# A change to a kernel

A Trainium2 kernel in Tile. Each change is traced through the code before it is run; then its result is given, and at the end why.

## The inputs

From the reference program:

~~~python
D_MODEL = 1024
BATCH = 1
SEQ = 512
DEPTH = 1
ATTN_HEADS = D_MODEL // 256
ATTN_HEAD_DIM = 64
ATTN_V_DIM = 2 * ATTN_HEAD_DIM
ATTN_QK_WIDTH = ATTN_HEADS * 2 * ATTN_HEAD_DIM
ATTN_V_WIDTH = ATTN_HEADS * ATTN_V_DIM
Q_BLOCK = 128
NEG_INF = -1e30
REL_BUCKETS = 32
REL_MAX_DISTANCE = 128
SSM_GROUP_CH = 16
SSM_WIDTH = D_MODEL // 2
SSM_GROUPS = SSM_WIDTH // SSM_GROUP_CH
SSM_STATE = 64
SSM_DT_MIN = 1e-3
SSM_DT_MAX = 1e-1
SSM_EIG_MAX_RE = -1e-4
N_BRANCHES = 2
SPLIT_Q = ATTN_QK_WIDTH
SPLIT_K = SPLIT_Q + ATTN_QK_WIDTH
SPLIT_V = SPLIT_K + ATTN_V_WIDTH
SPLIT_U = SPLIT_V + SSM_WIDTH
IN_WIDTH = SPLIT_U + N_BRANCHES * D_MODEL
MOE_GROUPS = 4
MOE_EXPERTS_PER_GROUP = 8
MOE_EXPERTS = MOE_GROUPS * MOE_EXPERTS_PER_GROUP
MOE_TOP_K = 2
MOE_D_FF = D_MODEL // 2
MOE_BLOCK = 256
NORM_EPS = 1e-6
SUBLN_EPS = 1e-5
kernel_name = 'hybrid_diffattn_s5_hiermoe_block'
~~~

The reference program's inputs, by name, type and shape:

~~~text
x: float32 [1, 512, 1024]
c: float32 [1, 1024]
w_ada: float32 [1, 1024, 6144]
b_ada: float32 [1, 6144]
norm1_g: float32 [1, 1024]
w_in: float32 [1, 1024, 4096]
rel_bias: float32 [32, 4]
lambda_q1: float32 [1, 64]
lambda_k1: float32 [1, 64]
lambda_q2: float32 [1, 64]
lambda_k2: float32 [1, 64]
subln_g: float32 [1, 128]
ssm_lambda_re: float32 [1, 32, 64]
ssm_lambda_im: float32 [1, 32, 64]
ssm_log_step: float32 [1, 32]
ssm_b_re: float32 [1, 32, 64, 16]
ssm_b_im: float32 [1, 32, 64, 16]
ssm_c_re: float32 [1, 32, 16, 64]
ssm_c_im: float32 [1, 32, 16, 64]
ssm_d: float32 [1, 32, 16]
w_glu: float32 [1, 512, 1024]
w_proj_attn: float32 [1, 512, 1024]
w_proj_ssm: float32 [1, 512, 1024]
w_out: float32 [1, 1024, 1024]
norm2_g: float32 [1, 1024]
w_router_group: float32 [1, 1024, 4]
b_router_group: float32 [1, 4]
w_router_expert: float32 [1, 4, 1024, 8]
b_router_expert: float32 [1, 4, 8]
w_expert_in: float32 [1, 32, 1024, 1024]
w_expert_out: float32 [1, 32, 512, 1024]
final_g: float32 [1024]
~~~

## The kernel

This version passes the check below. Parts that the changes do not touch are left out, as marked.

~~~python
import math
from contextlib import ExitStack
from itertools import zip_longest
import concourse.bass as bass
import concourse.tile as tile
from concourse import mybir
from concourse._compat import with_exitstack
F32 = mybir.dt.float32
F32R = mybir.dt.float32r
BF16 = mybir.dt.bfloat16
I32 = mybir.dt.int32
AF = mybir.ActivationFunctionType
OP = mybir.AluOpType
AX = mybir.AxisListType
PSUM = bass.MemoryType.PSUM
DRAM = bass.MemoryType.DRAM
T, D = 512, 1024
KC = D // 128
NT = T // 128
NE = 32
CAP = 64
H = 4
NST = 16
MAGIC = 12582912.0
TWO_PI = 2.0 * math.pi
C1 = 6.28125
C2 = float(round((TWO_PI - C1) * 2 ** 19) / 2 ** 19)
C3 = TWO_PI - C1 - C2
INV_2PI = 1.0 / TWO_PI
LAMBDA_INIT = 0.8 - 0.6 * math.exp(-0.3 * 0)
SUBLN_EPS = 1e-5
# ... lines 32 to 44 stand in the diff
CST = {"iota": 0, "ustr": 512, "tri": 640, "tri4": 704, "i64": 720, "tok": 784, "m32": 792}
NCST = 824
def _ap(t, off, pat):
    a = t[:] if not isinstance(t, bass.AP) else t
    return bass.AP(tensor=a.tensor, offset=a.offset + off, ap=pat)
@with_exitstack
def hybrid_block(ctx: ExitStack, tc: tile.TileContext, x, cols, cst, ada_a, ada_b, b_rows, bc_rows, lamv, relb,
                 onehot, units, rw, rb, bpad, cpad, w_ein, w_eout, out):
    nc = tc.nc
    V, S, G, TE = nc.vector, nc.scalar, nc.gpsimd, nc.tensor
    per = ctx.enter_context(tc.tile_pool(name="per", bufs=1))
    psum = ctx.enter_context(tc.tile_pool(name="psum", bufs=1, space=PSUM))
    dram = ctx.enter_context(tc.tile_pool(name="dram", bufs=1, space=DRAM))
    def bank(i, shape=(128, 512), name=None):
        return psum.tile(list(shape), F32, tag=f"b{i}", name=name or f"bank{i}")
    p1 = ExitStack()
    late = p1.enter_context(tc.tile_pool(name="late", bufs=1))
# ... lines 62 to 67 stand in the diff
    kept = [None]
    def emit(o, f):
        if kept[0] is None:
            return f()
        kept[0].append((0.1 + math.prod(o.shape[1:]) / 960, f))
    def tt(o, a, b, op, eng=None):
        return emit(o, lambda: (eng or V).tensor_tensor(o, a, b, op=op))
    def ts(o, a, s1, op0, s2=None, op1=None, eng=None):
        return emit(o, lambda: (eng or V).tensor_scalar(o, a, s1, s2, op0=op0, **({"op1": op1} if op1 is not None else {})))
    def stt(o, a, s, b, op0, op1, **k):
        return emit(o, lambda: V.scalar_tensor_tensor(o, a, s, b, op0=op0, op1=op1, **k))
    def in_steps(stages):
        for fs in stages:
            ops = []
            for f in fs:
                kept[0] = []
                f()
                ops.append(kept[0])
                kept[0] = None
            for row in zip_longest(*ops):
                for t, f in filter(None, row):
                    f()
                    yield t
    def f32(a):
        return a.bitcast(F32)
    colt = per.tile([128, NCOL], F32, name="colt")
    nc.sync.dma_start(colt, cols)
    xs = [per.tile([128, D], F32, name=f"X{i}", tag=f"X{i}") for i in range(NT)]
    for i in range(NT):
        nc.sync.dma_start(xs[i], x[i * 128:(i + 1) * 128, :])
    cstt = per.tile([128, NCST], F32, name="cstt")
    ident = colt[:, COL["ident"]:COL["ident"] + 128]
    iota = cstt[:, 0:512]
    i64 = cstt[:, CST["i64"]:CST["i64"] + 64]
    def col(name, n=1, off=0):
        return colt[:, COL[name] + off:COL[name] + off + n]
    def const(name, v, dt=F32, shape=(128, 1)):
        t = per.tile(list(shape), dt, name=name)
        V.memset(t, v)
        return t
# ... lines 108 to 113 stand in the diff
        if u not in wst:
            wst[u] = mid.tile([128, 1024], F32, tag="WS", bufs=NWS, name=f"ws{u}")
            nc.sync.dma_start(wst[u], units[u])
    def unit_parts(u):
        load(u)
        st = wst[u]
        if u >= 44:
            v = st.rearrange("p (k f) -> p k f", k=2)
            tt(v, v, gate1[0][:, None, 512 * (u >= 48):512 * (u >= 48) + 512].to_broadcast([128, 2, 512]), OP.mult, eng=G)
        hi = split.tile([128, 1024], F32R, tag="WH", bufs=NWH, name=f"wh{u}")
        lo = split.tile([128, 1024], F32R, tag="WL", bufs=NWH, name=f"wl{u}")
        wu[u] = [(hi[:, 512 * q:512 * q + 512], lo[:, 512 * q:512 * q + 512]) for q in range(2)]
        return (lambda: S.activation(hi, st, AF.Copy) if u else V.tensor_copy(hi, st)), lambda: tt(lo, st, f32(hi), OP.subtract)
    def unit(u):
        if u not in wu:
            for f in unit_parts(u):
                f()
        return wu[u]
    def ahead(u):
        for v in range(u, min(u + 2, NU)):
            unit(v)
    def blk(b, n=1):
        if b % 8 == 0:
            ahead(b // 8)
        hi, lo = unit(b // 8)[(b % 8) // 4]
        o = 128 * (b % 4)
        return hi[:, o:o + 128 * n], lo[:, o:o + 128 * n]
    def mm3(o, w, xx, start, stop, w_first=True):
        wh, wl = w
        xh, xl = xx
        prs = ((wh, xh), (wh, xl), (wl, xh))
        for i, (a, b) in enumerate(prs):
            if not w_first:
                a, b = b, a
            TE.matmul(o, a, b, start=start and i == 0, stop=stop and i == 2)
    def mm3x(o, st, mv, start, stop):
        (sh, sl), (mh, ml) = st, mv
        for i, (a, b) in enumerate(((sh, mh), (sh, ml), (sl, mh))):
            TE.matmul(o, a, b, start=start and i == 0, stop=stop and i == 2)
    cact = early.tile([128, KC], F32, name="cact")
    S.activation(cact, col("c", 8), AF.Silu)
    c32 = early.tile([128, KC, 32], F32, tag="c32", name="c32")
    V.tensor_copy(c32, cact[:, :, None].to_broadcast([128, KC, 32]))
    def pair(shape=(128, 2, 512), name="pair"):
        return psum.tile(list(shape), F32, tag="b23", name=name)
    def two(i, name):
        if i == 0:
            return [bank(0, name=name), bank(1, name=name)]
        t = pair(name=name)
        return [t[:, 0], t[:, 1]]
    prm = early.tile([128, 32, NST], F32, tag="prm", name="prm")
    names = ("lr", "st", "mag", "ang", "k", "r", "ar", "sn", "cs", "are", "aim", "fh", "fl", "f4h", "f4l", "den", "nr",
# ... lines 166 to 168 left out
    ki = early.tile([128, NST], I32, name="ki")
    def exp_(o, v, k, r):
        ts(r, v, -87.0, OP.max, 88.0, OP.min)
        ts(k, r, 1.0 / math.log(2.0), OP.mult, MAGIC, OP.add)
        ts(k, k, -MAGIC, OP.add)
        stt(r, k, -LN2_HI, r, OP.mult, OP.add)
        stt(r, k, -LN2_LO, r, OP.mult, OP.add)
        ts(o, r, 1.0 / 5040, OP.mult)
        for f in (720, 120, 24, 6, 2, 1):
            stt(o, o, 1.0 / f, r, OP.add, OP.mult)
        ts(ki, k, 127.0, OP.add)
        ts(ki, ki, 23, OP.logical_shift_left)
        stt(o, o, 1.0, ki.bitcast(F32), OP.add, OP.mult)
    def mag_(p):
        tt(p["t0"], p["lr"], p["st"], OP.mult)
# ... lines 184 to 186 left out
    def params_a():
        p = P_
        ts(p["lr"], lre, -1e-4, OP.min)
        return [[lambda: exp_(p["st"], lst, p["k"], p["t1"]), lambda: den_(p)], [lambda: mag_(p), lambda: range_(p)]]
    def range_(p):
        tt(p["ang"], lim, p["st"], OP.mult)
        src, k = p["ang"], p["sn"]
        for _ in range(2):
            ts(k, src, INV_2PI, OP.mult, MAGIC, OP.add)
            ts(k, k, -MAGIC, OP.add)
# ... lines 197 to 200 left out
        ts(p["r"], p["r"], 3.1415925, OP.min, -3.1415925, OP.max)
# ... lines 202 to 207 left out
    def phase_(p):
        ts(p["fh"], p["r"], INV_2PI, OP.mult, 3072.0, OP.add)
        ts(p["fh"], p["fh"], -3072.0, OP.add)
# ... lines 211 to 213 left out
        ts(p["f4l"], p["fl"], 4.0 * INV_2PI, OP.mult)
        ts(p["k"], p["fh"], 4.0, OP.mult, MAGIC, OP.add)
        ts(p["k"], p["k"], -MAGIC, OP.add)
# ... lines 217 to 222 left out
    def coef_(p):
        ts(p["nr"], p["are"], -1.0, OP.add)
# ... lines 225 to 234 left out
    def params_b():
        p = P_
        p.update(k0r=p["cor"], k0i=p["coi"], k1r=p["st"], k1i=p["ang"], k2r=p["sn"], k2i=p["cs"], k3r=p["den"], k3i=p["nr"],
                 c1r=p["are"])
        return [[lambda: a_(p), lambda: phase_(p)],
                [lambda: ts(p["c1i"], p["aim"], -1.0, OP.mult), lambda: coef_(p)],
# ... lines 241 to 243 left out
    def rsqrt(o, v, tmp):
        ts(o.bitcast(I32), v.bitcast(I32), -0.5, OP.mult, 1597463007.0, OP.add)
        for _ in range(3):
# ... lines 247 to 249 left out
    st4 = per.tile([128, 4, NT], F32, name="st4")
# ... lines 251 to 257 left out
    ts(v, v, 1.0 / D, OP.mult, 1e-6, OP.add)
    rsqrt(y, v, t)
    def scale_x(c0, c1, act=False):
        for i in range(NT):
            v, r = xs[i][:, c0:c1], st4[:, 1, i:i + 1]
            S.activation(v, v, AF.Copy, scale=r) if act else ts(v, v, r, OP.mult)
    bp = t1("tmp1", [128, 2, 512], name="bp")
    tx = [late.tile([128, 512], F32, tag="mag", bufs=2, name="tx") for i in range(2)]
# ... lines 266 to 277 left out
    def powers(o, src_, key, m, q, half, tmp):
        t0, n = NST // 2 * half, NST // 2
        a, b = (w32(P_[f"{key}{m}{w}"], t0, n) for w in "ri")
        x_, y_ = (src_[:, ri].rearrange("p (t h) -> p t h", h=32)[:, t0:t0 + n] for ri in range(2))
        cmul(o[0][:, :, q], o[1][:, :, q], a, b, x_, y_, tmp.rearrange("p (t h) -> p t h", h=32)[:, :n])
    def setup_b(half):
        for tg in (("gate2", "xs1"), ("X2", "X3"))[half]:
            pool = mid if tg == "xs1" else per
            BE[half].append(pool.tile([128, NST // 2, 4, 32], F32, tag=tg, name="BE"))
        for q in range(4):
            powers(BE[half], bp, "k", 3 - q, q, half, tx[0])
    def setup_c():
        c0 = t1("AD0", [128, 2, 512], name="c0")
        nc.sync.dma_start(c0, cpad)
        ts(c0[:, 1], c0[:, 1], -1.0, OP.mult)
        return c0
    def setup_g(c0, half):
        m32 = cstt[:, CST["m32"]:CST["m32"] + 32]
        gp = bank(4, (128, 2, 128), "gp")
        for c in range(2):
            for j in range(4):
                t_ = 4 * c + j
                for ri in range(2):
                    t8 = 8 * half + t_
                    TE.matmul(gp[32 * j:32 * j + 32, c], c0[:, ri, 32 * t8:32 * t8 + 32], BE[half][ri][:, t_], start=ri == 0,
                              stop=ri == 1, skip_group_check=True)
        gt = late.tile([128, 2, 128], F32, tag="mag", bufs=2, name="gt")
# ... lines 305 to 307 left out
        gp = bank(4, (128, 2, 4, 32), "gp")
        for c in range(2):
            TE.transpose(gp[:, c].rearrange("p j h -> p (j h)"), gt[:, c], ident)
        for c in range(2):
            i = 2 * half + c
            g = per.tile([128, 4, 4, 32], F32, tag=("P0", "rt")[c], name="G") if half else t1(f"v{2 + c}", [128, 4, 4, 32], name="G")
            G_.append(g)
            G.memset(g, 0.0)
# ... lines 316 to 321 left out
    def table(c):
# ... lines 323 to 328 left out
        ts(kk, ph, MAGIC, OP.add, -MAGIC, OP.add)
# ... lines 330 to 332 left out
        ts(kk, ph, MAGIC, OP.add, -MAGIC, OP.add)
# ... lines 334 to 343 left out
    def ssm_w(c, ps):
        W[c] = per.tile([128, 2, 4, 128], F32, tag="X1", name="W")
        for ri in range(2):
            for j in range(4):
                b = BE[c // 2][ri][:, 4 * (c % 2) + j].rearrange("p q h -> p (q h)")
                TE.transpose(ps[ri][:, j], b, ident)
            S.copy(W[c][:, ri], ps[ri])
    hh, hl = (per.tile([128, KC, T], F32R, tag=a, name=a) for a in ("hh", "hl"))
    def hT(k):
        return hh[:, k], hl[:, k]
    ADA_TAGS = ["sgA0", "sgA1", "xs0", "xs1", ("k0", "k1"), ("k2", "k3"), ("v0", "v1"), ("v2", "v3"), ("q0", "q1"), ("q2", "q3"),
                ("cos2", "sin2"), ("cos3", "sin3"), "BT0", "BT1", "CT0", "CT1"]
    au = {}
    def load_ada(k):
        au[k] = []
        for i in range(2 * k, 2 * k + 2):
            tg = ADA_TAGS[i]
            if isinstance(tg, str):
                a = t1(tg, [128, 4, 2, 128], name=f"ada{i}")
                nc.sync.dma_start(a, ada_a[i])
                au[k] += [a[:, j] for j in range(4)]
            else:
                for h_ in range(2):
                    a = t1(tg[h_], [128, 2, 2, 128], name=f"ada{i}")
                    nc.sync.dma_start(a, ada_a[i][:, 2 * h_:2 * h_ + 2])
                    au[k] += [a[:, j] for j in range(2)]
    for f in (0, "u0", 1, "u1", 2, "u2", 3, "b", 4, "u3", 5, "c", 6, 7):
        if f == "b":
            load_bc()
        elif f == "c":
# ... lines 374 to 376 left out
    gsc = early.tile([128, KC, 2], F32, name="gsc")
    mvs = {}
    g1b = early.tile([128, KC], F32, name="g1b")
    stt(g1b, col("bada", KC), 1.0, col("g1", KC), OP.add, OP.mult)
    def mod_a(k):
        mvs[k] = bank(6, (128, 130), name="mv")
        for j in range(4):
            for g in range(4):
                TE.matmul(mvs[k][32 * g:32 * g + 32, :128], c32[:, 4 * (g % 2) + j], au[k][4 * (g % 2) + j][:, g // 2], start=j == 0,
                          stop=j == 3, skip_group_check=True)
    rows_ = {}
    def mod_row(k):
        rows_[k] = early.tile([128, 128], F32, tag="mrow", name="mrow")
        S.copy(rows_[k], mvs[k][:, :128])
    def mod_b(k):
        row = rows_[k]
        cp = mvs[k][:, 128:130]
        TE.matmul(cp, row, col("sel", 2), start=True, stop=True)
# ... lines 395 to 398 left out
    def xpose_x(k):
        xTp[k] = bank(7, name="xT")
        for i in range(NT):
            TE.transpose(xTp[k][:, i * 128:(i + 1) * 128], xs[i][:, k * 128:(k + 1) * 128], ident)
    hfs = {}
    def make_h(k):
        g, s_ = gsc[:, k, 0:1], gsc[:, k, 1:2]
        hfs[k] = late.tile([128, T], F32, tag="hf", bufs=2, name="hf")
# ... lines 407 to 410 left out
    for _ in in_steps(params_a()):
        pass
    setup = in_steps([*params_b(), [lambda: setup_b(0)], [lambda: table(0)], [lambda: setup_b(1)]])
    def beside(t):
        while t > 0:
            t -= next(setup, t)
    with tc.manual_schedule(engines={mybir.EngineType.PE, mybir.EngineType.DVE, mybir.EngineType.Activation}):
        wp = bank(5, name="wp")
        for _ in range(36):
            TE.matmul(wp, obf, obf[:, None, :].to_broadcast([128, 4, 128]), start=True, stop=True)
        acc = two(0, "acc0") + two(1, "acc2") + [bank(m, name=f"acc{m}") for m in (4, 5)]
# ... lines 422 to 432 left out
        for k in range(KC):
            first, second = unit_parts(UNITS[k]) if k in UNITS else (lambda: None, ) * 2
            for n in range(3 * 6):
                m, w = (n // 2, n % 2) if n < 12 else (n - 12, 2)
                b = 6 * k + m
                hi, lo = (a[:, 128 * (b % 4):128 * (b % 4) + 128] for a in wu[b // 8][(b % 8) // 4])
                TE.matmul(acc[m], (hi, lo, hi)[w], hT(k)[w // 2], start=k == 0 and n < 12 and w == 0, stop=k == KC - 1 and w == 2)
                if k == KC - 1:
# ... lines 441 to 443 left out
                    elif n == NW:
                        ssm_w(0, [bank(7 - ri, (128, 4, 128), "bt0") for ri in range(2)])
                elif n == NMA:
                    mod_a(k + 1)
                    mod_row(k + 1)
                elif n == NXT:
                    xpose_x(k + 1)
                elif n == NMB:
# ... lines 452 to 462 left out
    for _ in setup:
        pass
# ... lines 465 to 477 left out
    def abank(name="acc"):
        flip[0] ^= 1
        return bank(flip[0], name=name)
    def in_chunk(b0):
        ps = abank()
        for k in range(KC):
            mm3(ps, blk(b0 + k), hT(k), k == 0, k == KC - 1)
            tick()
# ... lines 486 to 493 left out
    def do_v():
        ps = [bank(b, name="vps") for b in (0, 1, 5, 6)]
        for k in range(KC):
            xh, xl = hT(k)
            vw = blk(96 + 4 * k, 4)
            for i in range(NT):
                tk = slice(i * 128, (i + 1) * 128)
                mm3x(ps[i], (xh[:, tk], xl[:, tk]), vw, k == 0, k == KC - 1)
                tick()
# ... lines 503 to 505 left out
    SGS = ["BT0", "BT1", "CT0", "CT1"]
    SGA = ["sgA0", "sgA1", "xs0", "xs1"]
    thA, thS = [None] * 4, [None] * 4
    def gate_steps(br, m):
        lst_, tg = ((thA, SGA[m // 2]), (thS, SGS[m // 2]))[br]
        ps = abank()
        for k in range(KC):
            mm3(ps, blk(128 + 64 * br + 8 * m + k), hT(k), k == 0, k == KC - 1)
            yield
        if m % 2 == 0:
            lst_[m // 2] = t1(tg, [128, 2, T], name=f"th{br}{m}")
        S.activation(lst_[m // 2][:, m % 2], ps, AF.Tanh, scale=0.5)
# ... lines 518 to 521 left out
            ssm_u(c)
            ps = pair((128, 2, 4, 128), "bt")
            ssm_w(c, [ps[:, ri] for ri in range(2)])
    def ssm_rotate(c):
        z = per.tile([128, 2, 4, 128], F32, tag="X0", name="z")
        bu = pair((128, 2, 4, 128), "bu")
        for ri in range(2):
            for j in range(4):
                TE.matmul(bu[:, ri, j], W[c][:, ri, j], U[c][:, j], start=True, stop=True)
        m12 = t1("tmp0", [128, 2, 4, 128], name="m12")
        m34 = t1("tmp1", [128, 2, 4, 128], name="m34")
        cs, sn = cosT[c], sinT[c]
        tt(m12[:, 0], bu[:, 0], cs, OP.mult)
        tt(m34[:, 1], bu[:, 0], sn, OP.mult)
        tt(m12[:, 1], bu[:, 1], sn, OP.mult)
        tt(m34[:, 0], bu[:, 1], cs, OP.mult)
        tt(z[:, 0], m12[:, 0], m12[:, 1], OP.add)
        tt(z[:, 1], m34[:, 0], m34[:, 1], OP.subtract)
        return z
    def ssm_scan(c, z):
        mg = late.tile([128, 4, 128], F32, tag="mag", bufs=2, name="mag")
        S.copy(mg, bT(P_["mag4"], c))
        V.memset(mg[:, :, 0:1], 0.0)
        mgf = mg.rearrange("p j b -> p (j b)")
        for ri in range(2):
# ... lines 547 to 553 stand in the diff
        cs, sn = cosT[c], sinT[c]
        tt(m12[:, 0], z[:, 0], cs, OP.mult)
        tt(m12[:, 1], z[:, 1], sn, OP.mult)
        tt(m34[:, 0], z[:, 1], cs, OP.mult)
        tt(m34[:, 1], z[:, 0], sn, OP.mult)
        for ri, m, op in ((0, m12, OP.subtract), (1, m34, OP.add)):
            tt(x_[:, ri, :, 1:128], m[:, 0, :, 0:127], m[:, 1, :, 0:127], op)
        return x_
    def ssm_y(c, x_):
        yp = bank(4, (128, 4, 128), "yp")
        for j in range(4):
            for ri in range(2):
                TE.matmul(yp[:, j], CA[c // 2][ri][:, 4 * (c % 2) + j].rearrange("p q h -> p (q h)"), x_[:, ri, j], start=ri == 0,
                          stop=False)
            TE.matmul(yp[:, j], G_[c][:, j].rearrange("p q h -> p (q h)"), U[c][:, j], start=False, stop=True)
        f = late.tile([128, T], F32, tag="hf", bufs=2, name="yf")
        for j in range(4):
            for p in range(4):
                S.activation(f[32 * j:32 * j + 32, p::4], yp[32 * p:32 * p + 32, j], AF.Gelu_apprx_tanh)
        ygh[c] = t1(f"u{c}", [128, T], F32R, name=f"ygh{c}")
        ygl[c] = t1(f"cos{c}", [128, T], F32R, name=f"ygl{c}")
        S.copy(ygh[c], f)
        tt(ygl[c], f, f32(ygh[c]), OP.subtract)
    def ssm_steps():
        z, x_ = None, None
        for c in range(4):
            z = ssm_rotate(c)
            if c + 1 < 4:
                ssm_in(c + 1)
            yield
            ssm_scan(c, z)
            yield
            if c:
                ssm_y(c - 1, x_)
                bias_load(c - 1)
                yield
            x_ = ssm_back(c, z)
            yield
            if c == 0:
                for p in range(4):
                    for half in range(2):
                        powers(CA[half], c0, "c", p + 1, p, half, tx[1])
                        yield
                for half in range(2):
                    setup_g(c0, half)
                    yield
            if c + 1 < 4:
                table(c + 1)
                yield
        ssm_y(3, x_)
# ... lines 604 to 626 stand in the diff
    nc.sync.dma_start(rbt, relb)
    lamt = early.tile([128, 4, 64], F32, name="lamt")
    nc.sync.dma_start(lamt, _ap(lamv, 0, [[0, 128], [64, 4], [1, 64]]))
    tv = mid.tile([4, 640], F32, tag="WS", bufs=NWS, name="tv")
    for j in range(2):
        ps = bank(5 + j, (4, 320), "tvp")
        TE.matmul(ps, rbt, oht[:, 320 * j:320 * j + 320], start=True, stop=True)
        S.copy(tv[:, 320 * j:320 * j + 320], ps)
    tvd = dram.tile([4, 640], F32, name="tvd")
    nc.sync.dma_start(tvd, tv)
    bsd = dram.tile([H, 128, T], F32, name="bsd")
    nc.sync.dma_start(bsd, _ap(tvd, 127, [[640, H], [-1, 128], [1, T]]))
    Bt = {}
    def bias_load(h):
        Bt[h] = t1(f"sin{h}", [128, T], name=f"B{h}")
        nc.sync.dma_start(Bt[h], bsd[h])
    lmt = per.tile([128, 8], F32, name="lmt")
# ... lines 644 to 663 stand in the diff
    qs, kd, kl = {}, {}, {}
    def part_tile(tag, shape, name):
        return (early if tag == "AD0" else per).tile(shape, F32R, tag=tag, name=name)
    def halves_of(h):
        qs[h] = part_tile(("AD0", "X1")[h % 2], [128, 2, T], "qs")
        kd[h] = part_tile(("gate2", "X0")[h % 2], [128, 2, T], "kd")
        kl[h] = part_tile(("P0", "rt")[h % 2], [128, T], "kl")
        sides = [(slice(64 * m, 64 * m + 64), slice(64 - 64 * m, 128 - 64 * m)) for m in range(2)]
        for m, (r, o) in enumerate(sides):
            V.tensor_copy(qs[h][r, m], qT[h][r])
            tt(qs[h][o, m], qT[h][r], f32(qs[h][r, m]), OP.subtract)
        yield
        for m, (r, o) in enumerate(sides):
            S.copy(kd[h][r, m], kT[h][r])
            tt(kl[h][r], kT[h][r], f32(kd[h][r, m]), OP.subtract)
            S.copy(kd[h][o, m], kT[h][r])
        yield
    def attn_scores(h, qb):
        if qb == 0:
            r0s[h] = early.tile([128, 5 * NT], F32, tag="r0", bufs=2, name="r0")
        n = 128 * (qb + 1)
        pp = pps[h, qb] = (early if qb < 2 else per).tile([128, 2, n], F32, tag=("c32", "prm", "X2", "X3")[qb], name="pp")
        sm = early.tile([128, 8], F32, tag="sm", bufs=4, name="sm")
        ps = two(1, "sc")
        for m in range(2):
            r = slice(64 * m, 64 * m + 64)
            cs = slice(128 * qb, 128 * qb + 128)
            TE.matmul(ps[m][:, :n], qs[h][:, m, cs], kd[h][:, m, :n], start=True, stop=False)
            TE.matmul(ps[m][:, :n], qs[h][r, m, cs], kl[h][r, :n], start=False, stop=True)
        for m in range(2):
            V.tensor_tensor_reduce(pp[:, m, :n], ps[m][:, :n], Bt[h][:, T - n:], 1.0, -3e38, OP.add, OP.max, sm[:, m:m + 1])
        ts(sm[:, 2:4], sm[:, 0:2], -1.0, OP.mult)
# ... lines 696 to 701 left out
    def attn_turn(h, qb):
        tp = bank(7, (128, 4, 128), "wtp")
        for kb in range(qb + 1):
            TE.transpose(tp[:, kb], pps[h, qb][:, 0, 128 * kb:128 * kb + 128], ident)
        wTs[h, qb] = t1(f"tmp{qb % 2}", [128, NT, 128], name="wT")
        S.copy(wTs[h, qb][:, :qb + 1], tp[:, :qb + 1])
    def attn_values(h, qb):
        if qb == 0:
            pvs[h] = bank(4 + h % 2, (128, NT, 128), "pv")
            ofs[h] = late.tile([128, NT, 128], F32, tag="mag", bufs=2, name="of")
        r0 = r0s[h]
        for kb in range(qb + 1):
            TE.matmul(pvs[h][:, qb], wTs[h, qb][:, kb], vt[kb][:, 128 * h:128 * h + 128], start=kb == 0, stop=kb == qb)
        S.activation(ofs[h][:, qb], pvs[h][:, qb], AF.Copy, scale=sms[h, qb][:, 6:7])
        V.tensor_tensor_reduce(scr2, ofs[h][:, qb], ofs[h][:, qb], 1.0, 0.0, OP.mult, OP.add, r0[:, 4 + qb:5 + qb])
    def attn_norm(h):
        r0 = r0s[h]
        ts(r0[:, 4:8], r0[:, 4:8], 1.0 / 128, OP.mult, SUBLN_EPS, OP.add)
        rsqrt(r0[:, 8:12], r0[:, 4:8], r0[:, 12:16])
        for qb in range(NT):
            ts(ofs[h][:, qb], ofs[h][:, qb], r0[:, 8 + qb:9 + qb], OP.mult)
    def attn_out(h):
        tp = bank(6, (128, NT, 128), "otp")
        for qb in range(NT):
            TE.transpose(tp[:, qb], ofs[h][:, qb], ident)
        f = late.tile([128, T], F32, tag="hf", bufs=2, name="of")
        yah[h] = t1(f"q{h}", [128, T], F32R, name=f"yah{h}")
        yal[h] = t1(f"k{h}", [128, T], F32R, name=f"yal{h}")
        tpf = tp.rearrange("p a b -> p (a b)")
        S.activation(yah[h], tpf, AF.Copy, scale=g08)
        ts(f, tpf, g08, OP.mult)
# ... lines 733 to 743 stand in the diff
                    yield
                if ps is pg:
                    th = late.tile([128, T], F32, tag="mag", bufs=2, name="thg")
                    S.activation(th, pg, AF.Tanh, scale=0.5)
            f = late.tile([128, T], F32, tag="hf", bufs=2, name="ysf")
            stt(f, th, 1.0, pl, OP.add, OP.mult)
            ysh[i] = t1(f"v{i}", [128, T], F32R, name=f"ysh{i}")
            ysl[i] = t1(f"sin{i}", [128, T], F32R, name=f"ysl{i}")
# ... lines 752 to 760 stand in the diff
    S.activation(lmt[:, 2:4], lmt[:, 0:2], AF.Exp)
    stt(lmt[:, 4:5], lmt[:, 2:3], LAMBDA_INIT, lmt[:, 3:4], OP.add, OP.subtract)
    nlam = lmt[:, 5:6]
    ts(nlam, lmt[:, 4:5], -1.0, OP.mult)
    after0.close()
    scr2 = early.tile([128, 128], F32, name="scr2")
    seq = [(h, qb) for h in range(H) for qb in range(NT)]
    NA = len(seq)
    for _ in halves_of(0):
        pass
    with tc.manual_schedule(engines={mybir.EngineType.PE}):
        fill(F0)
        for _ in steps:
            pass
        for t in range(NA + 3):
            if 2 <= t < NA + 2:
                attn_values(*seq[t - 2])
                if t % 4 == 1:
                    attn_norm(t // 4 - 1)
            if t < NA:
                attn_scores(*seq[t])
            if t < NA - 4 and t % 4 in (1, 2):
                if t % 4 == 1:
                    splits = halves_of(t // 4 + 1)
                next(splits)
            fill(FA)
            if 1 <= t < NA + 1:
                attn_turn(*seq[t - 1])
# ... lines 789 to 796 stand in the diff
    gate1.append(t1("tmp0", [128, D], name="gate1"))
    g2s = t1("tmp1", [128, D], name="g2s")
    sh2 = [late.tile([128, T], F32, tag="mag", bufs=2, name=f"sh2{i}") for i in range(2)]
    g2row = mid.tile([128, D], F32, tag="WS", bufs=NWS, name="g2row")
    nc.sync.dma_start(g2row, _ap(bc_rows, 0, [[0, 128], [1, D]]))
    nc.sync.dma_start(gate1[0], _ap(mrd, 0, [[0, 128], [1, D]]))
    for q in range(2):
        nc.sync.dma_start(sh2[q], _ap(mrd, D + T * q, [[0, 128], [1, T]]))
    nc.sync.dma_start(g2s, _ap(mrd, 2 * D, [[0, 128], [1, D]]))
    rows16 = per.tile([16, 128], F32, name="rows16")
    nc.sync.dma_start(rows16[0:8], _ap(mrd, 3 * D, [[128, 8], [1, 128]]))
    nc.sync.dma_start(rows16[8:16], bc_rows[1:2].rearrange("o (j c) -> (o j) c", c=128))
    stt(g2s, g2s, 1.0, g2row, OP.add, OP.mult)
    mh, ml = (per.tile([128, NT, D], F32R, tag=a, name=b) for a, b in (("hh", "mh"), ("hl", "ml")))
    for i in range(4):
        m2s = []
        for m in (2 * i, 2 * i + 1):
            pA, pS = two(m % 2, "pAS")
            for k in range(4):
                mm3(pA, blk(288 + 8 * m + k), (yah[k], yal[k]), k == 0, k == 3)
            for k in range(4):
                mm3(pS, blk(288 + 8 * m + 4 + k), (ysh[k], ysl[k]), k == 0, k == 3)
            a = t1(f"u{m % 2}", [128, T], name="ma")
            b = t1(f"u{2 + m % 2}", [128, T], name="mb")
            m2 = t1(f"cos{m % 4}", [128, T], name="m2")
# ... lines 822 to 833 left out
    nc.sync.dma_start(crow, _ap(rb, 0, [[0, 128], [1, 36]]))
    ubf = late.tile([128, 128], BF16, name="ubf")
    V.tensor_copy(ubf, cstt[:, CST["ustr"]:CST["ustr"] + 128])
    Msum = [per.tile([128, NE], BF16, name=f"Ms{i}") for i in range(NT)]
    Rm = per.tile([128, NT, NE], F32, name="Rm")
    Cw = per.tile([128, NT, NE], F32, name="Cw")
    cwt = per.tile([128, NT, NE // 2, 6], F32R, name="cwt")
    nx = per.tile([128, NT, 8], F32, name="nx")
    rt, nrt = per.tile([128, 592], F32, tag="rt", name="rt"), [0]
# ... lines 843 to 852 left out
    o1, o2 = (part(NT * 32, NT, 32) for _ in range(2))
    Ma = per.tile([128, NT, 4, 8], BF16, name="Ma")
# ... lines 855 to 857 left out
    h2h, h2l, xg_ = ([None] * NT for _ in range(3))
    def n_(i, j):
        return nx[:, i, j:j + 1]
    def inv_norm(i, s_):
        v, y, t = n_(i, 4), n_(i, 5), n_(i, 6)
        S.activation(t, s_, AF.Sqrt, bias=eps6, scale=1.0 / D)
        ts(v, s_, 1.0 / D, OP.mult, 1e-6, OP.add)
# ... lines 865 to 882 left out
    def x1_part(i, c0, n, ps):
        cs = slice(c0, c0 + n)
        tt(xs[i][:, cs], xs[i][:, cs], ps, OP.add)
        if c0 == 0 and i == NT - 1:
            xg_[i] = t1("tmp0", [128, D], name="xg")
            tt(xg_[i][:, cs], xs[i][:, cs], g2s[:, cs], OP.mult, eng=G)
        elif c0:
            if i < NT - 1:
                xg_[i] = per.tile([128, D], F32, tag="gate2", name="xg")
                tt(xg_[i][:, :T], xs[i][:, :T], g2s[:, :T], OP.mult, eng=G)
# ... lines 893 to 896 left out
        if c0 + n == D:
# ... lines 898 to 902 left out
    def turn(src_, key):
        nturn[0] ^= 1
        tp = bank(7, (128, 4, 128), "h2tp") if nturn[0] else pair((128, 8, 128), "h2tp")
        n = src_.shape[1] // 128
        for k in range(n):
            TE.transpose(tp[:, k], src_[:, 128 * k:128 * k + 128], ident)
        turned[key] = late.tile([128, 4, 128], F32, tag="hf", bufs=2, name="h2T")
        S.copy(turned[key][:, :n], tp[:, :n])
    def logits(lp, key, c0, n, start=True, stop=True):
        for k in range(n // 128):
            TE.matmul(lp, turned[key][:, k], rwt[:, c0 // 128 + k], start=start and k == 0, stop=stop and k == n // 128 - 1,
                      skip_group_check=True)
    P0 = per.tile([128, NT, 2, CAP], F32R, tag="P0", name="P0")
    lp4 = bank(6, (128, NT + 1, 72), "lp4")
# ... lines 917 to 919 left out
    def stage_l(i, c0=None, n=T):
        L = La[:, i]
        if c0 is None:
# ... lines 923 to 925 left out
        else:
# ... lines 927 to 931 left out
            if c0 + n < D:
# ... lines 933 to 937 left out
        ts(oga[:, i], rk4[:, 0], 0.0, OP.is_equal)
        stt(Ma[:, i], rk32[:, i], 2.0, oga[:, i][:, :, None].to_broadcast([128, 4, 8]), OP.is_lt, OP.mult)
    def stage_h(i):
        h2f = xg_[i]
        h2h[i], h2l[i] = mh[:, i], ml[:, i]
        for q in range(2):
# ... lines 944 to 946 left out
            else:
                S.activation(h2f[:, cs], h2f[:, cs], AF.Copy, scale=n_(i, 7))
                tt(h2f[:, cs], h2f[:, cs], sh2[q], OP.add, eng=G)
        for q in range(2):
            cs = slice(512 * q, 512 * q + 512)
            S.copy(h2h[i][:, cs], h2f[:, cs])
            if i < NT - 1 or q == 0:
                tt(h2l[i][:, cs], h2f[:, cs], f32(h2h[i][:, cs]), OP.subtract, eng=G)
    def stage_r(i):
        M = Ma[:, i].rearrange("p g e -> p (g e)")
        rp = lp4[:, i, 36:68]
        TE.matmul(rp, ubf, M, start=True, stop=i == 0, skip_group_check=True)
        if i:
            TE.matmul(rp, obf, Msum[i - 1], start=False, stop=True, skip_group_check=True)
# ... lines 961 to 970 left out
    def xg_mm(o, P, k, i, w, start):
        TE.matmul(o, (h2h, h2l)[w][i][:, 128 * k:128 * k + 128], P[:, i].rearrange("p a b -> p (a b)"), start=start,
                  stop=i == NT - 1 and w == 1, skip_group_check=True)
    def weights():
# ... lines 975 to 996 left out
        hi = cwt[:, :, :, 0:4:2]
        V.tensor_copy(hi, c4)
        tt(cwt[:, :, :, 1:4:2], c4, f32(hi), OP.subtract)
        V.tensor_copy(cwt[:, :, :, 4:6], cstt[:, CST["tok"]:CST["tok"] + 2 * NT].rearrange("p (t b) -> p t b", b=2)[
            :, :, None, :].to_broadcast([128, NT, NE // 2, 2]))
        cnt = bank(6, (128, NE), "cnt")
        TE.matmul(cnt, obf, Msum[NT - 1], start=True, stop=True)
        V.tensor_reduce(cf, cnt, axis=AX.X, op=OP.max)
        V.tensor_copy(ci, cf)
    cf = per.tile([128, 1], F32, name="cf")
    ci = per.tile([128, 1], I32, name="ci")
# ... lines 1008 to 1015 left out
    t_, l_, r_, h_, x_ = stage_t, stage_l, stage_r, stage_h, stage_x
    beside = {(0, 7): [(t_, 3)], (1, 1): [(l_, 3, 0)],
              (1, 3): [(t_, 0, T)], (1, 4): [(t_, 0)], (1, 7): [(l_, 0), (h_, 0)],
              (2, 3): [(t_, 1, T)], (2, 4): [(t_, 1)], (2, 5): [(r_, 0)], (2, 7): [(l_, 1), (h_, 1)],
              (3, 2): [(x_, 0)], (3, 4): [(t_, 2, T)], (3, 6): [(r_, 1), (t_, 2)], (3, 10): [(l_, 2), (h_, 2)],
              (3, 12): [(t_, 3, T, 256)],
              (3, 15): [(x_, 1), (l_, 3, T, 256), (t_, 3, 768, 256), (r_, 2), (l_, 3, 768, 256), (h_, 3), (x_, 2), (r_, 3),
                        (x_, 3)]}
    with tc.manual_schedule(engines={mybir.EngineType.PE}):
        po = two(0, "po") + two(1, "po")
# ... lines 1026 to 1034 left out
        for i in range(NT):
            ps = bank((5, 0, 1, 0)[i], name="po2")
            n = T if i < 3 else 256
            for s_ in range(KC * T // n):
                k, c0 = s_ % KC, n * (s_ // KC)
                if c0 and k == 0:
                    ps = bank(1, name="po2")
# ... lines 1042 to 1046 left out
            if i == 0:
                xg0 = [bank(4 + q, (128, 4, 128), name="xg") for q in range(2)]
    p1.close()
    p2 = ctx.enter_context(tc.tile_pool(name="p2", bufs=1, reuse_waits="tile"))
    p2r = ctx.enter_context(tc.tile_pool(name="p2r", bufs=1, reuse_waits="tile"))
# ... lines 1052 to 1054 left out
    def slot(name, n=None, t=F32):
        if n is None:
            n = nring[0] = nring[0] + 1
        return p2r.tile([128, 2, D], t, tag=f"r{FREED[n % RING]}", name=name)
# ... lines 1059 to 1090 left out
    def xpose(dst, src_, n, b, fast=False):
        for q in range(0, n, 4):
            tp = bank(b + (q // 4) % 2, (128, 4, 128), "xtp")
            for k in range(4):
                TE.transpose(tp[:, k], src_[:, 128 * (q + k):128 * (q + k) + 128], ident)
# ... lines 1096 to 1109 left out
    def gather(ps, P, h, between=None):
        n, per_bank = len(ps), 4 // len(ps)
        to = [x_half(p, h) for p in ps]
        for k0 in range(0, 4, per_bank):
            xg = bank(4 + k0 // per_bank, (128, per_bank, 128 * n), name="xg")
# ... lines 1115 to 1122 left out
    def places(p, P, j=0):
        ix = bank(6, (128, 6), "ix")
        for i in range(NT):
            TE.matmul(ix, P[:, i, 2 * j:2 * j + 2].rearrange("p a b -> p (a b)"), cwt[:, i, p], start=i == 0, stop=i == NT - 1)
        ws = p2.tile([128, 8], F32, tag="ws", bufs=4, name="ws")
# ... lines 1128 to 1131 left out
        ts(ws[:, 7:8], ws[:, 4:5], -1.0, OP.add)
        disp[p] = [ws]
    def back(p, PT=None):
        PT = PT or p2.tile([128, T], F32R, tag="PT", name="PT")
        ts(PT, iota, disp[p][0][:, 7:8], OP.is_equal)
# ... lines 1137 to 1146 left out
    def weigh(p, yb, q, tiles=None):
        yf, yh, yl = tiles or (p2.tile([128, 512], t, tag=a, name=a) for a, t in (("yf", F32), ("yh", F32R), ("yl", F32R)))
        stt(yf, yb, disp[p][0][:, 6:7], gate2[:, 512 * q:512 * q + 512], OP.mult, OP.mult)
# ... lines 1150 to 1152 left out
    def give_mm(p, y, i, ps):
        for w, a in enumerate(y):
            PT = disp[p][1][:, 128 * i:128 * i + 128]
            TE.matmul(ps, PT if len(y) == 2 else f32(PT), a, start=w == 0, stop=w == len(y) - 1)
# ... lines 1157 to 1159 left out
    def give(p, y, i, q, b):
        ps = bank(b, name="cb")
        give_mm(p, y, i, ps)
        add(i, 512 * q, ps)
    def hid_mm(p, hid, k):
        for q in range(2):
            for e in range(2):
                TE.matmul(hid[q][64 * e:64 * e + 64], xT[p, k // 4][:, k % 4, 64 * e:64 * e + 64], ring[p][k][:, e, 512 * q:512 * q + 512],
                          start=k == 0, stop=k == KC - 1, skip_group_check=True)
    def yb_mm(p, yb, hT_, f):
        for q in range(2):
            for e in range(2):
                TE.matmul(yb[q][64 * e:64 * e + 64], hT_[:, f, 64 * e:64 * e + 64],
                          ring[p][8 + f][:, e, 512 * q:512 * q + 512], start=f == 0, stop=f == 3,
                          skip_group_check=True)
    def overflow():
        cov = p2.tile([128, NT, NE], F32, tag="P", name="cov")
        ts(cov, Rm, CAP - 1000.0, OP.is_ge)
# ... lines 1178 to 1181 left out
        with tc.For_i(0, NE) as e:
            cv = p2.tile([128, NT], F32, tag="cv", name="cv")
            nc.sync.dma_start(cv, covd[bass.ds(e, 1)].rearrange("e p t -> p (e t)"))
            for i in range(NT):
# ... lines 1186 to 1189 left out
                hid = [bank(q, name="ohid") for q in range(2)]
                for kq in range(4):
                    w = slot("ow", free[0] + kq % 2)
                    nc.sync.dma_start(w, w_ein[bass.ds(e, 1), 256 * kq:256 * kq + 256].rearrange("e (k p) f -> p (e k) f", p=128))
                    for kk in range(2):
                        k = 2 * kq + kk
                        for q in range(2):
                            TE.matmul(hid[q], oxT[:, k], w[:, kk, 512 * q:512 * q + 512], start=k == 0, stop=k == KC - 1)
                hT_ = act_turn(act(hid))
                yb = [bank(4 + q, name="oyb") for q in range(2)]
                for fq in range(2):
                    w = slot("ow", free[0] + fq)
                    nc.sync.dma_start(w, w_eout[bass.ds(e, 1), 256 * fq:256 * fq + 256].rearrange("e (k p) f -> p (e k) f", p=128))
                    for kk in range(2):
                        f = 2 * fq + kk
                        for q in range(2):
                            TE.matmul(yb[q], hT_[:, f], w[:, kk, 512 * q:512 * q + 512], start=f == 0, stop=f == 3)
                for q in range(2):
                    cs = slice(512 * q, 512 * q + 512)
                    yf = p2.tile([128, 512], F32, tag="yf", name="oyf")
                    stt(yf, yb[q], cv[:, i:i + 1], gate2[:, cs], OP.mult, OP.mult)
                    tt(xs[i][:, cs], xs[i][:, cs], yf, OP.add)
    for i in range(RING):
        p2r.tile([128, 2, D], F32, tag=f"r{i}", name="low")
# ... lines 1214 to 1216 left out
    gate2 = per.tile([128, D], F32, tag="gate2", name="gate2")
    fg = [per.tile([128, 512], F32, tag=a, name="fg") for a in ("P0", "rt")]
    def to_all(dst, r, q):
        ps = bank(6 + q, name="row")
        for j in range(4):
            TE.matmul(ps[:, 128 * j:128 * j + 128], ident[0:16, 8 * r + 4 * q + j:8 * r + 4 * q + j + 1].to_broadcast([16, 128]), rows16,
                      start=True, stop=True, skip_group_check=True)
# ... lines 1224 to 1226 left out
    for p in range(NP - 1):
# ... lines 1228 to 1231 left out
        hid = [bank(q, name="hid") for q in range(2)]
# ... lines 1233 to 1251 left out
        elif p < NP - 3:
# ... lines 1253 to 1258 left out
        elif p == NP - 3:
# ... lines 1260 to 1267 left out
        for q in range(2 * (p < 2)):
            to_all(fg[q] if p else gate2[:, 512 * q:512 * q + 512], p, q)
        yb = two(1, "yb")
# ... lines 1271 to 1273 left out
    hid = [bank(q, name="hid") for q in range(2)]
# ... lines 1275 to 1292 left out
    pl = [bank(4 + j, name="cb") for j in range(2)]
    for j in range(2):
        give_mm(NP - 2, ys[1], 2 + j, pl[j])
    for j in range(2):
        tp = bank((7, 6)[j], (128, 4, 128), "xtp")[:, :2]
        for k in range(2):
            TE.transpose(tp[:, k], a[:, 256 * j + 128 * k:256 * j + 128 * k + 128], ident)
        (V.tensor_copy, S.copy)[j](hT_[:, 2 * j:2 * j + 2], tp)
    for j in range(2):
        add(2 + j, 512, pl[j])
# ... lines 1303 to 1312 left out
    def piece(q):
        c0, n = PIECES[q]
        yp[q] = bank(q % 2, name="yq")[:, :n]
        for f in range(4):
            for e in range(2):
                TE.matmul(yp[q][64 * e:64 * e + 64], hT_[:, f, 64 * e:64 * e + 64], ring[NP - 1][8 + q][:, e, f],
                          start=f == 0, stop=f == 3, skip_group_check=True)
        ys[q] = [yfs[:, 0, c0:c0 + n]]
        stt(ys[q][0], yp[q], disp[NP - 1][0][:, 6:7], gate2[:, c0:c0 + n], OP.mult, OP.mult)
# ... lines 1322 to 1328 left out
    def to_tokens(qs_, i):
        for q in qs_:
# ... lines 1331 to 1333 left out
            elif q == 2:
                wide[2, i] = bank(4 + i, name="cb")
# ... lines 1336 to 1342 left out
    def root(i):
        S.activation(t4[:, i:i + 1], nxf[:, 8 + i:9 + i], AF.Sqrt, bias=v4[:, i:i + 1], scale=1.0 / D)
    def inverse(i):
        v, y, t = (a[:, i:i + 1] for a in (v4, y4, t4))
        emit(y, lambda: V.reciprocal(y, t))
        stt(v, nxf[:, 8 + i:9 + i], 1.0 / D, v, OP.mult, OP.add)
# ... lines 1349 to 1356 left out
    def in_turns(*fs):
        for _ in in_steps([fs]):
            pass
# ... lines 1360 to 1378 left out
    for i in range(NT):
        square(1, i)
        tt(fo[i][:, 0, :512], xs[i][:, :512], fg[0], OP.mult, eng=G)
    piece(3)
    piece(4)
    for i in range(NT):
        to_tokens((2, 3, 4), i)
        if i == 0:
            ts(v4, nxf[:, 0:4], 1.0 / D, OP.mult, 1e-6, OP.add)
            stt(v4, nxf[:, 4:8], 1.0 / D, v4, OP.mult, OP.add)
            add_square(2, 0)
            root(0)
        elif i < 3:
# ... lines 1392 to 1402 left out
def _layout(inputs):
# ... lines 1404 to 1409 left out
    ba = g["b_ada"][0].reshape(6, D)
# ... lines 1411 to 1425 left out
    L["cst"] = np.concatenate([
        np.tile(iot, (128, 1)), np.triu(np.ones((128, 128), f), 1),
        np.tile(np.tril(np.ones((8, 8), f), -1).reshape(1, 64), (128, 1)),
        np.tile(np.tril(np.ones((4, 4), f), -1).reshape(1, 16), (128, 1)), np.tile(iot[:64] - 1000, (128, 1)), tok,
# ... lines 1430 to 1432 left out
    L["ada_b"] = wa[:, :, 2:].transpose(2, 0, 1, 3, 4).reshape(32, 128, 1024)
    L["b_rows"] = ba[2:]
    L["bc_rows"] = np.stack([g["norm2_g"][0], g["final_g"]])
    L["lamv"] = np.stack([g["lambda_q1"][0], g["lambda_k1"][0], g["lambda_q2"][0], g["lambda_k2"][0]])
    L["relb"] = np.concatenate([g["rel_bias"], np.ones((1, H), f)], 0)
# ... lines 1438 to 1483 left out
    r = np.concatenate([g["w_router_group"][0], g["w_router_expert"][0].transpose(1, 0, 2).reshape(D, NE)], 1)
# ... lines 1485 to 1499 left out
def kernel(**inputs):
# ... lines 1501 to 1506 left out
    o = nc.dram_tensor("out", (T, D), F32, kind="ExternalOutput").ap()
# ... lines 1508 to 1510 left out
    return r.results[0]["out"].reshape(1, T, D)
~~~

## The check

Each version is built for the chip and then run in the instruction-level simulator with its race detector on. The run must end, and the outputs must be finite and agree with the reference within bounds. A version can fail by a data race, a semaphore race, a deadlock, NaN or inf, wrong values, a read of memory that it has not written, or a refusal by the build. The simulator fills memory that was never written with NaN and refuses most reads of bytes that still belong to an earlier tile. Tile gives a tile its slot at its first write; tiles of one tag take their slots in the order in which the code first writes them, while other ready work may be reordered; a deadlock over slots is found when the kernel is built.

## Change 1, to the kernel above

~~~diff
--- before.py
+++ after.py
@@ -32,13 +32,13 @@
 LN2_HI = 0.693359375
 LN2_LO = math.log(2.0) - LN2_HI
 NWS = 4
-NWH = 4
+NWH = 3
 RING = 17
 NMA, NXT, NMB, NW = 1, 4, 6, 8
 B1, B2 = [1.8] * 8, [1.2] * 8
 UNITS = {0: 1, 1: 2, 2: 3, 4: 4, 5: 5, 7: 6}
-FREED = [*range(4, 17), 0, 1, 2, 3]
-FA, FB, F0 = 4, 4, 8
+FREED = [*range(3, 17), 0, 1, 2]
+FA, FB, F0 = 3, 2, 4
 GIVE = {2: (0, 1, 2, 3), 5: (4, 5, 6, 7)}
 COL = {"c": 0, "bada": 8, "g1": 24, "subg": 32, "lre": 33, "lim": 49, "ls": 65, "dsk": 81, "ident": 85, "sel": 213}
 NCOL = 215
@@ -62,6 +62,8 @@
     split = p1.enter_context(tc.tile_pool(name="split", bufs=1))
     early = p1.enter_context(tc.tile_pool(name="early", bufs=1))
     mid = p1.enter_context(tc.tile_pool(name="mid", bufs=1))
+    for tag in ("xr", "ad"):
+        early.tile([128, 1024], F32, tag=tag, name=tag)
     def t1(tag, shape, dt=F32, name=None):
         pool = late if tag[:-1] == "tmp" else mid if tag[:-1] in ("BT", "CT", "sgA", "xs") else early
         return pool.tile(list(shape), dt, tag=tag, name=name or tag)
@@ -108,6 +110,7 @@
     obf = const("obf", 1.0, BF16, (128, 128))
     eps6 = const("eps6", 1e-6)
     halfpi = const("halfpi", math.pi / 2)
+    ones = const("ones", 1.0, F32, (128, 32))
     NU = 52
     wu, wst, gate1 = {}, {}, []
     def load(u):
@@ -547,7 +550,7 @@
             v = z[:, ri].rearrange("p j b -> p (j b)")
             V.tensor_tensor_scan(v, mgf, v, 0.0, op0=OP.mult, op1=OP.add)
     def ssm_back(c, z):
-        x_ = t1("xs0", [128, 2, 4, 128], name="xri")
+        x_ = t1("xr", [128, 2, 4, 128], name="xri")
         V.memset(x_[:, :, :, 0:1], 0.0)
         m12 = t1("tmp0", [128, 2, 4, 128], name="m12")
         m34 = t1("tmp1", [128, 2, 4, 128], name="m34")
@@ -604,23 +607,33 @@
         bias_load(3)
         yield
     mrd = dram.tile([4, D], F32, name="mrd")
-    mvb = {}
-    AD_TAGS = ["sgA0", "sgA1", "gate2", "AD0"]
-    def ada_unit(i):
-        r, k = i // 8, i % 8
+    NB = 32
+    sums, nada = {}, [0, 0]
+    def ada_unit():
+        i = nada[0]
+        nada[0] += 1
+        if i >= NB:
+            return
+        r, k = i // KC, i % KC
+        st = mid.tile([128, 1024], F32, tag="WS", bufs=NWS, name="adaw")
+        nc.sync.dma_start(st, ada_b[i])
         if k == 0:
-            mvb[r] = bank(7, (128, 256), name="mvb")
-        tg = AD_TAGS[i % (2 if i < 16 else 4)]
-        st = per.tile([128, 1024], F32, tag=tg, name="adaw") if tg == "gate2" else t1(tg, [128, 1024], name="adaw")
-        nc.sync.dma_start(st, ada_b[i])
+            sums[r] = t1("ad", [128, 1024], name="adas")
+            ts(sums[r], st, cact[:, 0:1], OP.mult, eng=G)
+        else:
+            G.scalar_tensor_tensor(sums[r], st, cact[:, k:k + 1], sums[r], op0=OP.mult, op1=OP.add)
+    def ada_row():
+        r = nada[1]
+        if nada[0] < KC * r + KC or r >= NB // KC:
+            return
+        nada[1] += 1
+        mv = bank(7, (128, 256), name="mvb")
         for j in range(4):
-            TE.matmul(mvb[r][32 * j:32 * j + 32], c32[:, k], st[:, 256 * j:256 * j + 256], start=k == 0, stop=k == KC - 1,
-                      skip_group_check=True)
-        if k == 7:
-            mr = early.tile([128, 256], F32, tag="mr", name="mr")
-            nc.sync.dma_start(mr, _ap(b_rows, r * D, [[256, 4], [0, 32], [1, 256]]))
-            tt(mr, mvb[r], mr, OP.add)
-            nc.sync.dma_start(mrd[r:r + 1].rearrange("o (j n) -> (o j) n", j=4), mr[0:128:32])
+            TE.matmul(mv[32 * j:32 * j + 32], ones, sums[r][:, 256 * j:256 * j + 256], start=True, stop=True, skip_group_check=True)
+        mr = early.tile([128, 256], F32, tag="mr", name="mr")
+        nc.sync.dma_start(mr, _ap(b_rows, r * D, [[256, 4], [0, 32], [1, 256]]))
+        tt(mr, mv, mr, OP.add)
+        nc.sync.dma_start(mrd[r:r + 1].rearrange("o (j n) -> (o j) n", j=4), mr[0:128:32])
     oht = mid.tile([33, 640], F32, tag="WS", bufs=NWS, name="oht")
     rbt = early.tile([33, H], F32, name="rbt")
     nc.sync.dma_start(oht, onehot)
@@ -644,20 +657,25 @@
     nlam = lmt[:, 5:6]
     g08 = lmt[:, 6:7]
     ts(g08, col("subg"), 1.0 - LAMBDA_INIT, OP.mult)
-    NSTEP, NSSM, NADA = 80, 27, 60
+    NSTEP, NSSM = 144, 27
     steps = ssm_steps()
     done = [0]
     def tick():
         n = done[0]
         done[0] += 1
-        if n >= NSTEP:
-            return
         if (n + 1) * NSSM // NSTEP > n * NSSM // NSTEP:
             next(steps, None)
-        if n < NADA and (n + 1) * 32 // NADA > n * 32 // NADA:
-            ada_unit(n * 32 // NADA)
+        if n % 8 == 4:
+            ada_unit()
+            if n % 64 == 4:
+                ada_unit()
+        if n % 8 == 0:
+            ada_row()
     for m in range(6):
         do_qk(m)
+    for m in range(8):
+        for _ in gate_steps(0, m):
+            tick()
     do_v()
     yah, yal = [None] * 4, [None] * 4
     pps, sms, wTs, pvs, r0s, ofs = {}, {}, {}, {}, {}, {}
@@ -733,11 +751,11 @@
         tt(yal[h], f, f32(yah[h]), OP.subtract)
     ysh, ysl = [None] * 4, [None] * 4
     def fill_steps():
-        for br, m in [(0, m) for m in range(8)] + [(1, m) for m in range(8)]:
-            for _ in gate_steps(br, m):
+        for m in range(8):
+            for _ in gate_steps(1, m):
                 yield
         for i in range(4):
-            pl, pg = two(i % 2, "plg")
+            pl, pg = two(0, "plg")
             for o, ps in ((0, pg), (4, pl)):
                 for k in range(4):
                     mm3(ps, blk(256 + 8 * i + o + k), (ygh[k], ygl[k]), k == 0, k == 3)
@@ -752,9 +770,16 @@
             S.copy(ysh[i], f)
             tt(ysl[i], f, f32(ysh[i]), OP.subtract)
     fills = fill_steps()
+    nfill = [0]
     def fill(n):
         for _ in range(n):
-            next(fills, None)
+            if next(fills, done) is done:
+                return
+            nfill[0] += 1
+            if nfill[0] % 8 == 4:
+                ada_unit()
+            elif nfill[0] % 8 == 0:
+                ada_row()
     for j in range(2):
         V.tensor_tensor_reduce(lamt[:, 2 * j], lamt[:, 2 * j], lamt[:, 2 * j + 1], 1.0, 0.0, OP.mult, OP.add,
                                lmt[:, j:j + 1])
@@ -789,8 +814,11 @@
             if t >= 4 and t % 4 == 2:
                 attn_out(t // 4 - 1)
             fill(FB)
-        for _ in fills:
-            pass
+        fill(NB * KC)
+        while nada[0] < NB:
+            ada_unit()
+        while nada[1] < NB // KC:
+            ada_row()
     xs = [per.tile([128, D], F32, name=f"x1_{i}", tag=f"X{i}") for i in range(NT)]
     for i in range(NT):
         nc.sync.dma_start(xs[i], x[i * 128:(i + 1) * 128, :])
~~~

### Trace

1. The hunks in order.
 - `NWH` goes 4→3 (tags WH and WL). `FREED` becomes a rotation starting at 3, and `FA, FB, F0` become 3, 2, 4.
 - Tags `xr` and `ad`, 4 KiB each, are declared in `early`.
 - `ones` [128,32] is added in `per`.
 - `x_` moves from `xs0` to `xr`.
 - The ada units move from PE accumulation in bank 7 to GpSimd sums in `ad`. Their weights go through WS, and `ada_row` does one matmul set in bank 7.
 - `tick` has new rates, with NSTEP=144. `gate_steps(0, m)` moves ahead of `do_v`.
 - `fill_steps` keeps branch 1 only, `plg` always takes `two(0)`, `fill` issues ada work, and a final flush is added.

2. Space. WH and WL each lose one 4 KiB slot, so `split` shrinks by 8192 B. `xr` and `ad` add 8192 B to `early`. `ones` adds 128 B to `per`. The net growth is 128 B; the full total cannot be formed from the printed lines. `FREED` is `[3..16, 0, 1, 2]`, 17 distinct values for RING=17, so every ring tag is still named once.

3. The dummy tiles `early.tile(..., tag=tag, name=tag)` are never written. A slot is given at first write, so they hold none. `t1("xr")` and `t1("ad")` both fall through to `early`, with 4 KiB shapes, so the tags match.

4. Do three WH slots suffice with the new unit order? `do_qk` appears to use units 6..11 (its body is left out). `ahead(11)` would then also build unit 12, and the next consumers are units 16..23, with unit 12 read only in `do_v`. Hand run: 10, 11, 12 hold three slots. Unit 16 takes the slot of 10, and 17 takes that of 11, whose matmuls were already emitted. Unit 18, built in `ahead(17)`, needs the slot of 16, whose eight blocks were emitted before.
 So unit 12 stays resident and two slots alternate. `ahead(23)` builds 24 into the slot of 22.

5. Continuing step 4: in `do_v`, `ahead(12)` finds 12 in `wu` and builds 13 into the slot of 23. `ahead(13)` builds 14 into the slot of 12, and `ahead(14)` builds 15. `ahead(15)` finds 16 already in `wu` and does nothing. Then `ahead(24)` finds 24 resident and builds 25. This rests on slots coming from a free pool rather than fixed rotation. Under fixed rotation, 18 would need the slot of 12 and would wait on later PE work. Tile allocates from the free pool, so no cycle results.

6. Ada pacing against the single `ad` slot. Must `ada_row(r)` precede the unit that starts row r+1? Units: n=4 issues two (nada=2), then n=12..52 raises nada to 8. At n=56 row 0 passes `nada[0] < 8`, and unit 8 comes at n=60. n=68 gives two (11), n=108 gives 16, and row 1 is emitted at n=112 before unit 16 at n=116. n=132 gives two (20), and n=140 gives 21. Total ticks: 48+64+32 = 144.
 In `fill`, counts 4, 12 and 20 raise nada to 24, row 2 goes at 24, and unit 24 at 28. Unit 31 comes at 84 and row 3 at 88. Branch 1 gives 64 steps and the lower part 4×8=32, so 96 suffices. Each row is emitted before its buffer's next owner.

7. Are the new sums well defined? At k=0, `ts(sums[r], st, cact[:, 0:1], OP.mult, eng=G)` writes all 1024 columns. For k≥1 the add is in place. The four `ones` matmuls sum 128 partitions into quadrants 0..3, each `start=True, stop=True` over 256 columns. This equals the old sum over k of `c32[:, k]` against the weights, with the same replication over 32 rows. `mr[0:128:32]` picks one row per quadrant as before.

8. GpSimd legality. All operands of the new GpSimd instructions are SBUF F32, and `cact` is a [128,1] column. Each Pool instruction in the chain reads the same partitions its own core wrote, so the Trainium skill's GPSIMD warning about different cores does not bite, and Tile adds semaphores regardless. PSUM is touched only by PE and by `tt(mr, mv, mr, OP.add)`, with a single PSUM input on VectorE. Whether the builder has `G.scalar_tensor_tensor` is not printed; the Trainium skill does not list it among GPSIMD's common operations. A small doubt remains.

9. WS sharing. `adaw` takes one of four slots and is freed by one GpSimd op. `oht` and `tv` are written before the first tick and freed by a matmul and a DMA. GpSimd's `ad` wait is on PE work emitted earlier (step 6), so no sync-queue load waits on something behind it.

10. `thA` now arrives early. Its tags are `sgA0, sgA1, xs0, xs1`. The old adaw users of sgA0/sgA1 are gone, and `xri` left `xs0`. `xs1` holds half of `BE[0]`, whose last readers are `ssm_w(1)` (SSM step 1) and `setup_g(c0, 0)`. The steps of c=0 are rotate, scan, back, eight powers, then setup_g: number 12. Step 12 falls at (n+1)·27/144 = 12, so n=63. The first write of `thA[3]` follows the tick n=103. The old reader is emitted first.

11. SSM completion before attention. Step 27 falls at n=143 and covers `ssm_y(2)`, the last read of `G_[2]` in tag P0. `halves_of(0)` then takes AD0, gate2 and P0: `c0` and `BE[0]` are finished by step 13, P0 by step 27. Of the tags that `halves_of` takes, the rest of the SSM uses X0 and rt, taken by `halves_of(1)` and `halves_of(3)` only after `for _ in steps`.

12. Banks. `do_v` holds 0, 1, 5, 6 through n=112..143, meeting SSM steps 21..27 that use 4 and b23. `ssm_in(3)` runs in step 20, n=106, before that. Row 1 at n=112 uses bank 7, disjoint. `plg` in banks 0 and 1 leaves b23 to `sc`.

13. Does the `mag` tag (two slots) deadlock with the earlier `thg`? Fill number at turn t runs 4+5t+1..4+5t+5. thg0 comes at 69 (t=12), with only `ofs[2]` held. Its stt is at 73 (t=13). thg1 comes at 77, in FA of t=14, with `ofs[2]` and `ofs[3]` held. It waits for `attn_out(2)`, later in PE order at t=14. PE work in between is `pl` matmuls into bank 0 (freed by the stt at 73) and `attn_turn` on scores of t=13; neither needs thg1. `ofs[2]` was normalised at t=13. The wait ends. thg2 at 85 and thg3 at 93 meet only `ofs[3]` and a thg already consumed.

14. Weighing. The riskiest new access is unit 12 held in WH while 16..24 pass through; free-pool allocation closes it. Next are thg1, and the `ad` reuse closed by step 6. Left are the unprinted GpSimd method and the 128 B growth. Forecast: the version should pass, with a slot deadlock or a build refusal as the leading ways to be wrong.

Verdict before the run: it passes the check (chance of passing: 80 in 100).

### Result

The version was refused by the build.

~~~text
ValueError: I-948: Engine Pool is invalid for TensorScalarPtr instruction. Must be DVE. A scalar_tensor_tensor runs only on the Vector engine (DVE), and the compiler refuses the program. Use nc.vector.scalar_tensor_tensor
  line 491, in do_qk: ps = in_chunk(48 + 8 * m)
  line 488, in in_chunk: tick()
  line 671, in tick: ada_unit()
  line 624, in ada_unit: G.scalar_tensor_tensor(sums[r], st, cact[:, k:k + 1], sums[r], op0=OP.mult, op1=OP.add)
~~~

## Trying a fix

Step 8 left this open: whether GpSimd takes `G.scalar_tensor_tensor`. The message says Pool is invalid for it, through `do_qk`, `tick` and line 624. The `k == 0` branch uses `ts`. A repair must keep the GpSimd sum but split multiply and add.

~~~diff
--- before.py
+++ after.py
@@ -622,5 +622,6 @@
             ts(sums[r], st, cact[:, 0:1], OP.mult, eng=G)
         else:
-            G.scalar_tensor_tensor(sums[r], st, cact[:, k:k + 1], sums[r], op0=OP.mult, op1=OP.add)
+            ts(st, st, cact[:, k:k + 1], OP.mult, eng=G)
+            tt(sums[r], sums[r], st, OP.add, eng=G)
     def ada_row():
         r = nada[1]
~~~

`ts` on GpSimd with a `cact` column was already called for unit 0 before the refused call of unit 1, and `tt` with `eng=G` is used in `unit_parts`. The product goes into the WS tile in place, so no space is added, and its slot is released after the add. The refusal may have hidden a slot deadlock or the unprovable space total with `ones`; these keep the chance well below certainty. Chance of passing: 76 in 100.

The patched version deadlocked.

~~~text
DeadlockException: Deadlock detected!
Tile xg_3837 (needed by I-3838, InstTensorTensor from kernel.py::76) is waiting for a slot of tag 'gate2' of pool 'per' (bufs=1); all of that tag's slots are held by xg_3772.
Tile wh51_3732 (needed by I-3734, InstActivation from kernel.py::129) is waiting for a slot of tag 'WH' of pool 'split' (bufs=3); all of that tag's slots are held by wh48_3687, wh49_3718, wh50_3725.
If the tiles on a line above must be live at the same time, raise bufs= for their tag or give some of them another tag.
  line 1537, in kernel: with tile.TileContext(nc, schedule_with_timeline_sim=True) as tc:
~~~

### A second try, on top of the first

The GpSimd refusal is gone; a deadlock that it hid now shows. `wh51` waits for tag WH, whose three slots hold `wh48`, `wh49` and `wh50`. A unit carries two 512-column blocks, so eight `k` blocks of one output half need four units, 48 to 51. The last loop walks `k` again for every token tile `i`, so all four likely stay live until `i == 3`. PE then cannot finish `i == 0`, so the `xg` wait on `gate2` likely follows from it. `NWH` 4→3 set this off, and step 4 stopped at unit 24. WL has the same shortage. A repair must supply a fourth 4 KiB pair. `NWH = 4` would add 8192 B; `xr` and `ad` are idle after `ssm_y(3)` and `ada_row`, so unit 51 can take them.

~~~diff
--- before.py
+++ after.py
@@ -124,6 +124,9 @@
             v = st.rearrange("p (k f) -> p k f", k=2)
             tt(v, v, gate1[0][:, None, 512 * (u >= 48):512 * (u >= 48) + 512].to_broadcast([128, 2, 512]), OP.mult, eng=G)
-        hi = split.tile([128, 1024], F32R, tag="WH", bufs=NWH, name=f"wh{u}")
-        lo = split.tile([128, 1024], F32R, tag="WL", bufs=NWH, name=f"wl{u}")
+        if u == NU - 1:
+            hi, lo = (t1(a, [128, 1024], F32R, name=f"{a}{u}") for a in ("xr", "ad"))
+        else:
+            hi = split.tile([128, 1024], F32R, tag="WH", bufs=NWH, name=f"wh{u}")
+            lo = split.tile([128, 1024], F32R, tag="WL", bufs=NWH, name=f"wl{u}")
         wu[u] = [(hi[:, 512 * q:512 * q + 512], lo[:, 512 * q:512 * q + 512]) for q in range(2)]
         return (lambda: S.activation(hi, st, AF.Copy) if u else V.tensor_copy(hi, st)), lambda: tt(lo, st, f32(hi), OP.subtract)
~~~

Units 48, 49 and 50 fill WH and WL, and 51 takes `xr` and `ad`, whose last readers stand earlier in PE order. Both tags already have 4 KiB, so nothing is added. New risk: ring tiles laid over `early` must now wait for unit 51, which earlier matmuls release, so no cycle should form. The 128 B of `ones` and the left-out lines of the tail remain the doubts; a pass is likelier than not. Chance of passing: 80 in 100.

The patched version passed the check.

The second run confirms both patches: the split GpSimd operations are accepted, and a fourth pair for unit 51 ends the wait. The patched version was not run on a chip. The patch cures the fault and keeps `NWH = 3`. It gives up the single-instruction accumulation, and it ties `xr` and `ad` up until unit 51's last matmul. `NWH = 4` is another place to mend only if the 8192 B named are freed elsewhere. Neither "must" in the tries is strict: the message itself offers VectorE for the accumulation, and another order of the last loop could need fewer units live at once. That all four units stay live until `i == 3` partly guesses at left-out lines.

## Why change 1 failed

The rule that decides the first fault is the builder's, printed in its message: a `scalar_tensor_tensor` belongs to VectorE alone. Before the change the helper `stt` kept to it by calling `V`, and the ada sums were accumulated by matmuls on PE. The split into a multiply and an add gives the same sum on the engine that the change chose.

The second fault has another rule. Tiles that must be live together cannot outnumber the slots of their tag when PE's order is fixed. The line that multiplies units by `gate1` uses `512 * (u >= 48)`, so units 48 to 51 belong to the second output half. The last loop takes `k = s_ % KC` inside each `i`, so each token tile likely needs all four again before any can be released. With `NWH = 4` they fitted exactly. The change took that slot away from both tags; the run that passed shows that three slots serve the units before 48. Using the change's own idle tiles restores the fourth pair.

On a chip. The build refuses this version, so no program exists and nothing reaches a chip.

The trace in hindsight. Step 8 failed. It said "Whether the builder has `G.scalar_tensor_tensor` is not printed", and still closed with "A small doubt remains". It checked memory and dtypes and left the engine's right to the opcode unsettled. The printed helpers pointed at the risk: `tt` and `ts` accept `eng`, while `stt` is fixed to `V`, and each printed GpSimd operation of the kernel before the change is a `tensor_tensor` or a memset. That is evidence rather than proof.

Steps 4 and 5 missed the second fault by where they stopped. They ran the slots by hand up to units 24 and 25, where each unit is used once and passed by. The output projection, whose loop returns to the same units for each token tile, was not counted. Step 14 then called unit 12 the riskiest access. It named both "a slot deadlock" and "a build refusal" as ways to be wrong, and both occurred, yet it gave 80.

Step 6's counts hold on recount: 144 ticks, 21 units by n=140, row 3 at fill 88. Step 10's figure also holds: 64·27/144 = 12, so n=63. Step 12 is off by one: SSM step 21 falls at n=111, before `do_v`, which meets steps 22 to 27; its bank argument does not change.

To carry over. When a change moves a fused vector instruction to GpSimd, check that opcode on that engine separately from its operands; a helper that offers an engine choice for some operations and fixes another to VectorE is a warning to count heavily. When a change lowers `bufs`, count the tiles live together at every user of the tag to the end of the kernel, above all in a loop that comes back to the same tiles.
